# A change to a kernel

A Trainium2 kernel in Tile for eight cores. Each change is traced through the code before it is run; then its result is given, and at the end why.

## The inputs

From the reference program:

~~~python
D_MODEL = 4096
BATCH = 1
SEQ = 256
DEPTH = 1
CHUNK = 64
GMLP_BLOCK = 128
GMLP_WIDTH = D_MODEL // 2
GMLP_GROUP_DIM = 128
GMLP_GROUPS = GMLP_WIDTH // GMLP_GROUP_DIM
DN_WIDTH = D_MODEL // 2
DN_HEAD_DIM = 128
DN_HEADS = DN_WIDTH // DN_HEAD_DIM
CONV_WIDTH = 4
NORM_EPS = 1e-6
IN_SIZES = (GMLP_WIDTH, GMLP_WIDTH, GMLP_WIDTH, 3 * DN_WIDTH, DN_WIDTH, DN_HEADS, DN_HEADS, D_MODEL, D_MODEL)
N_IN_COLS = 3 * GMLP_WIDTH + 4 * DN_WIDTH + 2 * DN_HEADS + 2 * D_MODEL
kernel_name = "hybrid_gmlp_gated_deltanet_trunk"
_first_inputs = setup_float32
_narrow_inputs = setup_float32
~~~

The reference program's inputs, by name, type and shape, before any split over the cores:

~~~text
x: bfloat16 [1, 256, 4096]
norm_g: bfloat16 [1, 4096]
w_in: bfloat16 [1, 4096, 22560]
conv_w: bfloat16 [1, 4, 6144]
a_log: bfloat16 [1, 16]
dt_bias: bfloat16 [1, 16]
dn_norm_g: bfloat16 [1, 128]
ln_g: bfloat16 [1, 2048]
ln_b: bfloat16 [1, 2048]
w_s: bfloat16 [1, 16, 128, 128]
b_s: bfloat16 [1, 16, 128]
w_br_gmlp: bfloat16 [1, 2048, 4096]
w_br_dn: bfloat16 [1, 2048, 4096]
w_out: bfloat16 [1, 4096, 4096]
final_g: bfloat16 [4096]
~~~

## The kernel

This version passes the check below.

~~~python
import concourse.bass as bass
import concourse.tile as tile
from concourse import mybir
from contextlib import ExitStack
BF = mybir.dt.bfloat16
F32 = mybir.dt.float32
AF = mybir.ActivationFunctionType
OP = mybir.AluOpType
AX = mybir.AxisListType
ALL8 = ("core_a", "core_b", "hbm")
EPS = 1e-6
RG = [list(range(8))]
def input_shard_spec():
    return {
        "x": (None, None, ALL8),
        "norm_g": (None, ALL8),
        "w_s": (None, ALL8, None, None),
        "b_s": (None, ALL8, None),
        "ln_g": (None, ALL8),
        "ln_b": (None, ALL8),
        "a_log": (None, ALL8),
        "dt_bias": (None, ALL8),
        "w_br_gmlp": (None, None, ALL8),
        "w_br_dn": (None, None, ALL8),
        "w_out": (None, None, ALL8),
        "final_g": (ALL8,),
    }
def kernel(tc, ins, outs):
    nc = tc.nc
    out = outs[0]
    V, S, G, T = nc.vector, nc.scalar, nc.gpsimd, nc.tensor
    x = ins["x"][0]
    w_in = ins["w_in"][0]
    pid_v = nc.vector.partition_id()
    with ExitStack() as es:
        cst = es.enter_context(tc.sbuf_pool(name="cst", bufs=1))
        wp = es.enter_context(tc.sbuf_pool(name="wp", bufs=9))
        sb = es.enter_context(tc.sbuf_pool(name="sb", bufs=1))
        tmp_es = ExitStack()
        tmp = tmp_es.enter_context(tc.sbuf_pool(name="tmp", bufs=1))
        xp_es = ExitStack()
        xp = xp_es.enter_context(tc.sbuf_pool(name="xp", bufs=1))
        def rsqrt(out, ap, add):
            G.tensor_scalar(out=out, in0=ap, scalar1=add, scalar2=None, op0=OP.add)
            G.tensor_tensor(out=out, in0=out, in1=mhalf[:, 0:ap.shape[1]], op=OP.pow)
        def ag(dst, src):
            with tc.collective(replica_groups=RG, shared_outs=[dst], sems=1) as cc:
                inc = cc.remote_dma_broadcast_einops(dst, src, remote_sem=cc.sems[0], repeat="R p f -> S p R f")
                cc.wait_inc(cc.sems[0], inc, acquire=[dst])
        xs = sb.tile([128, 2, 512], BF, name="xs")
        xv = x.rearrange("(t p) d -> p t d", p=128)
        hT = [sb.tile([128, 8, 256], BF, name="hT%d" % j) for j in range(4)]
        mine = [xp.tile([128, 256], BF, name="mine%d" % j) for j in range(4)]
        part = xp.tile([128, 66], F32, name="part")
        part_all = xp.tile([128, 8, 66], F32, name="part_all")
        win = w_in.rearrange("(k p) c -> p k c", p=128)
        def hk(k):
            return hT[k % 4][:, k // 4, :]
        wA = []
        def load_wA(i):
            w = wp.tile([128, 4, 3, 256], BF, name="w", tag="w")
            k0 = 16 * (i % 2) + i // 2
            for n in range(4):
                if i == 1 and n == 0:
                    V.tensor_copy(w[0:1, n, 0, 0:1], mine[0][0:1, 0:1])
                nc.sync.dma_start(
                    out=w[:, n, :, :],
                    in_=win[:, k0 + 4 * n, 6144:12288].rearrange("p (s c) -> p s c", s=3)[:, :, bass.ds(pid * 256, 256)])
            wA.append(w)
        gk = cst.tile([128, 4], BF, name="gk")
        nc.sync.dma_start(out=gk[:], in_=ins["norm_g"].rearrange("o (k p) -> p (o k)", p=128))
        pid = nc.sync.partition_id()
        S.dma_start(out=xs[:, :, 0:128], in_=xv[:, :, 0:128])
        S.dma_start(out=xs[:, :, 128:512], in_=xv[:, :, 128:512])
        wba = cst.tile([128, 4, 32], BF, name="wba")
        pid_s = nc.scalar.partition_id()
        S.dma_start(out=wba[:], in_=win[:, bass.ds(pid_s * 4, 4), 14336:14368])
        cwt = cst.tile([24, 128], BF, name="cwt")
        alb = cst.tile([128, 2], BF, name="alb")
        dtb = cst.tile([128, 2], BF, name="dtb")
        def load_small():
            cw = ins["conv_w"][0]
            for s in range(3):
                for b in range(2):
                    nc.sync.dma_start(out=cwt[(s * 2 + b) * 4:(s * 2 + b) * 4 + 4, :],
                                      in_=cw[:, bass.ds(pid * 256 + (s * 2048 + b * 128), 128)])
            nc.sync.dma_start(out=alb[:], in_=ins["a_log"][0:1, :].broadcast_to([128, 2]))
            nc.sync.dma_start(out=dtb[:], in_=ins["dt_bias"][0:1, :].broadcast_to([128, 2]))
        def p_in(c0, nk, width, i, dyn):
            return lambda: win[:, i * nk:(i + 1) * nk, bass.ds(pid * dyn + c0, width)]
        def p_loc(src, i):
            v = src.rearrange("(k p) c -> p k c", p=128)
            return lambda: v[:, i * 8:(i + 1) * 8, :]
        PIECES = []
        for c0 in (12288, 4096, 2048, 0):
            PIECES += [((16, 256), p_in(c0, 16, 256, i, 256)) for i in range(2)]
        for c0 in (14368, 18464):
            PIECES += [((8, 512), p_in(c0, 8, 512, i, 512)) for i in range(4)]
        for src, n in ((ins["w_br_gmlp"][0], 2), (ins["w_br_dn"][0], 2), (ins["w_out"][0], 4)):
            PIECES += [((8, 512), p_loc(src, i)) for i in range(n)]
        loaded = []
        def load_to(n):
            while len(loaded) < min(n, len(PIECES)):
                (nk, width), src = PIECES[len(loaded)]
                w = wp.tile([128, nk, width], BF, name="w", tag="w")
                h = nk // 2 if not loaded else nk
                for k in range(0, nk, h):
                    nc.sync.dma_start(out=w[:, k:k + h, :], in_=src()[:, k:k + h, :])
                loaded.append(w)
        def wpiece(i, ahead=7):
            load_to(i + 1 + ahead)
            return loaded[i]
        man_es = ExitStack()
        man_es.enter_context(tc.manual_schedule(engines={mybir.EngineType.PE, mybir.EngineType.DVE}))
        man_io = ExitStack()
        man_io.enter_context(tc.manual_schedule(engines={mybir.EngineType.Pool, mybir.EngineType.SP}))
        warm = cst.tile([128, 256], BF, name="warm")
        V.memset(warm[:], 0.0)
        idb = cst.tile([128, 128], BF, name="idb")
        G.memset(idb[:], 0.0)
        G.affine_select(out=idb[:], in_=idb[:], compare_op=OP.not_equal, fill=1.0, base=0,
                        pattern=[[-1, 128]], channel_multiplier=1)
        mhalf = cst.tile([128, 8], F32, name="mhalf")
        G.memset(mhalf[:], -0.5)
        onesf = cst.tile([128, 128], F32, name="onesf")
        G.memset(onesf[:], 1.0)
        idf = cst.tile([128, 128], F32, name="idf")
        G.tensor_copy(idf[:], idb[:])
        gT = cst.tile([128, 4], F32, name="gT")
        cwT = cst.tile([128, 24], F32, name="cwT")
        rstd = cst.tile([128, 2], F32, name="rstd")
        rstdh = cst.tile([128, 2], F32, name="rstdh")
        RB = cst.tile([128, 256], F32, name="RB")
        cp = tmp.tile([128, 3, 2, 260], BF, name="cp")
        G.memset(cp[:, :, :, 0:4], 0.0)
        onesb = cst.tile([128, 128], BF, name="onesb")
        G.memset(onesb[:], 1.0)
        upf = cst.tile([128, 128], BF, name="upf")
        G.affine_select(out=upf[:], in_=onesb[:], compare_op=OP.is_ge, fill=0.0, base=0,
                        pattern=[[1, 128]], channel_multiplier=-1)
        slf = cst.tile([128, 128], BF, name="slf")
        G.affine_select(out=slf[:], in_=onesb[:], compare_op=OP.is_gt, fill=0.0, base=0,
                        pattern=[[-1, 128]], channel_multiplier=1)
        msk = cst.tile([128, 2, 128], F32, name="msk")
        G.affine_select(out=msk[:, 0, :], in_=onesf[:], compare_op=OP.is_gt, fill=0.0, base=0,
                        pattern=[[1, 128]], channel_multiplier=-1)
        lvl = cst.tile([128, 7, 128], BF, name="lvl")
        blk = cst.tile([128, 8, 128], BF, name="blk")
        def blocks(l):
            s = 1 << l
            nb = 128 // s
            v = blk[:, l, :].rearrange("p (b s) -> p b s", s=s)
            G.affine_select(out=v, in_=onesb[:].rearrange("p (b s) -> p b s", s=s), compare_op=OP.is_ge, fill=0.0,
                            base=0, pattern=[[-s, nb], [0, s]], channel_multiplier=1)
            G.affine_select(out=v, in_=v, compare_op=OP.is_ge, fill=0.0, base=s - 1,
                            pattern=[[s, nb], [0, s]], channel_multiplier=-1)
        psM = es.enter_context(tc.psum_pool(name="psM", bufs=4, reuse_waits="tile"))
        psD = es.enter_context(tc.psum_pool(name="psD", bufs=3, reuse_waits="tile"))
        psT = es.enter_context(tc.psum_pool(name="psT", bufs=1, reuse_waits="tile"))
        def dtile(shape, dt=F32):
            return psD.tile(shape, dt, name="dn", tag="dn")
        def mtile(shape, dt=F32):
            return psM.tile(shape, dt, name="mm", tag="mm")
        acc = {n: mtile([128, 2, 256]) for n in ("q", "k", "vd")}
        wm = psT.tile([128, 256], F32, name="pt", tag="pt")
        def warm_up(n):
            for i in range(n):
                T.matmul(wm[:], lhsT=warm[:, 0:128], rhs=warm[:], start=True, stop=True)
        def xpose(j):
            tp = dtile([128, 256], BF)
            for t in range(2):
                T.transpose(tp[:, t * 128:(t + 1) * 128], xs[:, t, j * 128:(j + 1) * 128], idb[:])
            V.tensor_scalar(out=mine[j][:], in0=tp[:], scalar1=gT[:, j:j + 1], scalar2=None, op0=OP.mult)
        def mmA(i0, i1):
            for i in range(i0, i1):
                for m, n in enumerate(("q", "k", "vd")):
                    for b in range(2):
                        T.matmul(acc[n][:, b, :], lhsT=wA[i // 4][:, i % 4, m, b * 128:(b + 1) * 128],
                                 rhs=hT[i // 8][:, i % 8, :], start=False, stop=i == 31,
                                 skip_group_check=True)
        def mmH(t):
            for i in range(4):
                for m, n in enumerate(("q", "k", "vd")):
                    for b in range(2):
                        T.matmul(acc[n][:, b, t * 128:(t + 1) * 128], lhsT=wA[0][:, i, m, b * 128:(b + 1) * 128],
                                 rhs=hT[0][:, i, t * 128:(t + 1) * 128], start=i == 0 and b == 0 and t == 0, stop=False,
                                 skip_group_check=True)
        def ba_part():
            accb = dtile([128, 2, 32])
            for j in range(4):
                for t in range(2):
                    T.matmul(accb[:, t, :], lhsT=mine[j][:, t * 128:(t + 1) * 128], rhs=wba[:, j, :],
                             start=j == 0 and t == 0, stop=j == 3, skip_group_check=True)
            V.tensor_copy(part[:, 2:66], accb[:].rearrange("p t c -> p (t c)"))
        def masks():
            V.tensor_copy(msk[:, 1, :], upf[:])
            V.tensor_copy(blk[:, 0, :], idf[:])
            V.tensor_copy(blk[:, 7, :], onesb[:])
            for l in range(7):
                V.tensor_tensor(out=lvl[:, l, :], in0=blk[:, l + 1, :], in1=blk[:, l, :], op=OP.subtract)
                V.tensor_tensor(out=lvl[:, l, :], in0=lvl[:, l, :], in1=msk[:, 0, :], op=OP.mult)
        def row_scales():
            V.tensor_reduce(out=rstd[:], in_=part_all[:, :, 0:2].rearrange("p r t -> p t r"), op=OP.add, axis=AX.X)
            rsqrt(rstd[:], rstd[:], EPS)
            rh = tmp.tile([128, 2], BF, name="rh")
            rp = tmp.tile([128, 2, 2], F32, name="rp")
            V.tensor_copy(rh[:], rstd[:])
            V.tensor_copy(rp[:, 0, :], rh[:])
            V.tensor_tensor(out=rp[:, 1, :], in0=rstd[:], in1=rp[:, 0, :], op=OP.subtract)
            dgr = tmp.tile([128, 2, 2, 128], BF, name="dgr")
            for m in range(2):
                for t in range(2):
                    V.tensor_scalar(out=dgr[:, m, t, :], in0=idb[:], scalar1=rp[:, m, t:t + 1], scalar2=None, op0=OP.mult)
            V.tensor_scalar(out=rstdh[:], in0=rstd[:], scalar1=0.5, scalar2=None, op0=OP.mult)
            return dgr
        beta = tmp.tile([128, 2, 2], F32, name="beta")
        gp = tmp.tile([128, 2, 4], BF, name="gp")
        gU = tmp.tile([128, 2, 4, 128], BF, name="gU")
        def decay_terms():
            ba = tmp.tile([128, 2, 2, 2], F32, name="ba")
            for t in range(2):
                for q in range(2):
                    V.tensor_reduce(out=ba[:, t, q, :],
                                    in_=part_all[:, :, bass.ds(pid_v * 2 + (2 + t * 32 + q * 16), 2)].rearrange("p r h -> p h r"),
                                    op=OP.add, axis=AX.X)
            ya = tmp.tile([128, 2, 2], F32, name="ya")
            yb = tmp.tile([128, 2, 2], F32, name="yb")
            gl = tmp.tile([128, 2, 2], F32, name="gl")
            ea = tmp.tile([128, 2], F32, name="ea")
            S.activation(out=ea[:], in_=alb[:], func=AF.Exp)
            for t in range(2):
                V.scalar_tensor_tensor(out=ya[:, t, :], in0=ba[:, t, 1, :], scalar=rstd[:, t:t + 1], in1=dtb[:],
                                       op0=OP.mult, op1=OP.add)
            V.scalar_tensor_tensor(out=yb[:], in0=ya[:], scalar=-1.0, in1=ya[:], op0=OP.mult, op1=OP.min)
            S.activation(out=yb[:], in_=yb[:], func=AF.Exp)
            S.activation(out=yb[:], in_=yb[:], func=AF.Ln, bias=1.0)
            for t in range(2):
                V.tensor_scalar(out=beta[:, t, :], in0=ba[:, t, 0, :], scalar1=rstd[:, t:t + 1], scalar2=None, op0=OP.mult)
            V.scalar_tensor_tensor(out=gl[:], in0=ya[:], scalar=0.0, in1=yb[:], op0=OP.max, op1=OP.add)
            for t in range(2):
                V.scalar_tensor_tensor(out=gl[:, t, :], in0=gl[:, t, :], scalar=-1.0, in1=ea[:], op0=OP.mult, op1=OP.mult)
            glf = gl[:].rearrange("p t h -> p (t h)")
            V.tensor_copy(gp[:, 0, :], glf)
            V.tensor_tensor(out=gp[:, 1, :], in0=glf, in1=gp[:, 0, :], op=OP.subtract)
            gpf = tmp.tile([128, 2, 4], F32, name="gpf")
            V.tensor_copy(gpf[:], gp[:])
            for m in range(2):
                for c in range(4):
                    V.tensor_scalar(out=gU[:, m, c, :], in0=upf[:], scalar1=gpf[:, m, c:c + 1], scalar2=None, op0=OP.mult)
        with tc.collective(replica_groups=RG, shared_outs=[h[:] for h in hT] + [part_all[:]], sems=6) as cc:
            def cast(n, dst, src):
                return cc.remote_dma_broadcast_einops(dst, src, remote_sem=cc.sems[n], repeat="R p f -> S p R f")
            def await_cast(n, inc, dst):
                cc.wait_inc(cc.sems[n], inc, acquire=[dst])
            warm_up(14)
            V.tensor_copy(gT[:], gk[:])
            xpose(0)
            incs = [cast(5 * t, hT[0][:, :, t * 128:(t + 1) * 128], mine[0][:, t * 128:(t + 1) * 128]) for t in range(2)]
            wm = psT.tile([128, 256], F32, name="pt", tag="pt")
            warm_up(6)
            for i in range(8):
                load_wA(i)
                if i == 4:
                    load_small()
            load_to(1)
            for t in range(2):
                await_cast(5 * t, incs[t], hT[0][:, :, t * 128:(t + 1) * 128])
            sqj = xp.tile([128, 512], BF, name="sqj")
            for t in range(2):
                S.activation(out=sqj[:], in_=xs[:, t, :], func=AF.Square, scale=1.0 / 64, accum_out=part[:, t:t + 1])
            mmH(0)
            xpose(1)
            mmH(1)
            inc = cast(1, hT[1][:], mine[1][:])
            blocks(1)
            blocks(2)
            await_cast(1, inc, hT[1][:])
            mmA(4, 8)
            xpose(2)
            inc = cast(2, hT[2][:], mine[2][:])
            for l in range(3, 7):
                blocks(l)
            await_cast(2, inc, hT[2][:])
            mmA(8, 16)
            xpose(3)
            inc3 = cast(3, hT[3][:], mine[3][:])
            mmA(16, 17)
            ba_part()
            inc4 = cast(4, part_all[:], part[:])
            await_cast(3, inc3, hT[3][:])
            await_cast(4, inc4, part_all[:])
            masks()
            mmA(17, 24)
            load_to(2)
            ws = cst.tile([128, 2, 128], BF, name="ws")
            nc.sync.dma_start(out=ws[:], in_=ins["w_s"][0].rearrange("g p q -> p g q"))
            bs = cst.tile([128, 2, 128], BF, name="bs")
            nc.sync.dma_start(out=bs[:], in_=ins["b_s"][0:1, :, :].broadcast_to([128, 2, 128]))
            lng = cst.tile([128, 256], BF, name="lng")
            lnb = cst.tile([128, 256], BF, name="lnb")
            nc.sync.dma_start(out=lng[:], in_=ins["ln_g"].partition_broadcast(128) if hasattr(ins["ln_g"], "partition_broadcast") else ins["ln_g"][0:1, :].broadcast_to([128, 256]))
            nc.sync.dma_start(out=lnb[:], in_=ins["ln_b"][0:1, :].broadcast_to([128, 256]))
            fg = cst.tile([128, 512], BF, name="fg")
            nc.sync.dma_start(out=fg[:], in_=ins["final_g"].rearrange("(o c) -> o c", o=1).broadcast_to([128, 512]))
            dng = cst.tile([128, 1], BF, name="dng")
            nc.sync.dma_start(out=dng[:], in_=ins["dn_norm_g"].rearrange("o e -> e o"))
            cw_ps = psT.tile([128, 24], BF, name="pt", tag="pt")
            T.transpose(cw_ps[:], cwt[:], idb[0:24, 0:24])
            V.tensor_copy(cwT[:], cw_ps[:])
            mmA(24, 30)
            dgr = row_scales()
            rb_ps = psT.tile([128, 2, 128], F32, name="pt", tag="pt")
            for m in range(2):
                T.matmul(rb_ps[:], lhsT=onesb[:], rhs=dgr[:, m, :, :], start=m == 0, stop=m == 1)
            S.copy(RB[:], rb_ps[:])
            decay_terms()
            mmA(30, 32)
        rbb = RB[:].unsqueeze(1).broadcast_to([128, 2, 256])
        man_io.close()
        xp_es.close()
        tmp2 = tmp_es.enter_context(tc.sbuf_pool(name="tmp2", bufs=1, reuse_waits="tile"))
        yd_all = sb.tile([128, 8, 512], BF, name="yd_all")
        szd = sb.tile([128, 2, 256], BF, name="szd")
        shared = {}
        def delta_net():
            cv = tmp2.tile([128, 3, 2, 256], F32, name="cv")
            sT = tmp2.tile([128, 3, 2, 256], BF, name="sT")
            def conv(i, n):
                V.tensor_tensor(out=cp[:, i, :, 4:260], in0=acc[n][:], in1=rbb, op=OP.mult)
                for b in range(2):
                    c0 = (i * 2 + b) * 4
                    V.tensor_scalar(out=cv[:, i, b, :], in0=cp[:, i, b, 4:260], scalar1=cwT[:, c0 + 3:c0 + 4], scalar2=None, op0=OP.mult)
                    for j in range(3):
                        V.scalar_tensor_tensor(out=cv[:, i, b, :], in0=cp[:, i, b, 1 + j:257 + j],
                                               scalar=cwT[:, c0 + j:c0 + j + 1], in1=cv[:, i, b, :], op0=OP.mult, op1=OP.add)
                S.activation(out=sT[:, i, :, :], in_=cv[:, i, :, :], func=AF.Silu)
            conv(1, "k")
            dt_ps = dtile([128, 4, 128])
            yield 2.9
            T.matmul(dt_ps[:], lhsT=slf[:], rhs=gU[:, 0, :, :], start=True, stop=False)
            T.matmul(dt_ps[:], lhsT=slf[:], rhs=gU[:, 1, :, :], start=False, stop=True)
            EM = tmp2.tile([128, 4, 2, 128], F32, name="EM")
            ex = tmp2.tile([128, 4, 128], F32, name="ex")
            S.activation(out=ex[:], in_=dt_ps[:], func=AF.Exp)
            for m in range(2):
                G.tensor_tensor(out=EM[:, :, m, :], in0=ex[:], in1=msk[:, m:m + 1, :].broadcast_to([128, 4, 128]), op=OP.mult)
            gc_ps = dtile([128, 2, 4])
            for i, tri in enumerate((upf, slf)):
                for m in range(2):
                    T.matmul(gc_ps[:, i, :], lhsT=tri[:], rhs=gp[:, m, :], start=i == 0 and m == 0, stop=m == 1,
                             skip_group_check=True)
            gam = tmp2.tile([128, 2, 4], F32, name="gam")
            S.activation(out=gam[:], in_=gc_ps[:], func=AF.Exp)
            S.activation(out=beta[:], in_=beta[:], func=AF.Tanh, scale=0.5)
            V.tensor_scalar(out=beta[:], in0=beta[:], scalar1=0.5, scalar2=0.5, op0=OP.mult, op1=OP.add)
            betaf = beta[:].rearrange("p t h -> p (t h)")
            tok = tmp2.tile([128, 3, 4, 128], BF, name="tok")
            def to_tok(i):
                tps = psT.tile([128, 4, 128], BF, name="pt", tag="pt")
                for t in range(2):
                    for h in range(2):
                        T.transpose(tps[:, t * 2 + h, :], sT[:, i, h, t * 128:(t + 1) * 128], idb[:])
                S.copy(tok[:, i, :, :], tps[:])
            conv(0, "q")
            yield 4.2
            to_tok(1)
            conv(2, "vd")
            yield 4.4
            to_tok(0)
            sq = tmp2.tile([128, 8, 128], F32, name="sq")
            tokf = tok[:].rearrange("p i c d -> p (i c) d")
            V.tensor_tensor(out=sq[:], in0=tokf[:, 0:8, :], in1=tokf[:, 0:8, :], op=OP.mult)
            rn = tmp2.tile([128, 8], F32, name="rn")
            V.tensor_reduce(out=rn[:], in_=sq[:], op=OP.add, axis=AX.X)
            rsqrt(rn[:], rn[:], EPS)
            rq, rk = rn[:, 0:4], rn[:, 4:8]
            V.tensor_scalar(out=rq, in0=rq, scalar1=128.0 ** -0.5, scalar2=None, op0=OP.mult)
            sc = tmp2.tile([128, 4, 4], F32, name="sc")
            V.tensor_tensor(out=sc[:, 0, :], in0=rk, in1=betaf, op=OP.mult)
            V.tensor_tensor(out=sc[:, 1, :], in0=rq, in1=gam[:, 0, :], op=OP.mult)
            V.tensor_tensor(out=sc[:, 2, :], in0=sc[:, 0, :], in1=gam[:, 0, :], op=OP.mult)
            V.tensor_tensor(out=sc[:, 3, :], in0=rk, in1=gam[:, 1, :], op=OP.mult)
            dg = tmp2.tile([128, 4, 4, 128], BF, name="dg")
            bv = tmp2.tile([128, 4, 128], BF, name="bv")
            kd = tmp2.tile([128, 2, 128], BF, name="kd")
            bgk = tmp2.tile([128, 2, 128], BF, name="bgk")
            kq = tmp2.tile([128, 4, 4, 128], BF, name="kq")
            LA = tmp2.tile([128, 4, 2, 128], BF, name="LA")
            for c in range(4):
                V.tensor_scalar(out=dg[:, c, 0, :], in0=idb[:], scalar1=rk[:, c:c + 1], scalar2=None, op0=OP.mult)
                V.tensor_scalar(out=dg[:, c, 1, :], in0=idb[:], scalar1=sc[:, 0, c:c + 1], scalar2=None, op0=OP.mult)
                V.tensor_scalar(out=dg[:, c, 2, :], in0=idb[:], scalar1=rq[:, c:c + 1], scalar2=None, op0=OP.mult)
                if c >= 2:
                    V.tensor_scalar(out=dg[:, c, 3, :], in0=idb[:], scalar1=sc[:, 1, c:c + 1], scalar2=None, op0=OP.mult)
            yield 4.4
            to_tok(2)
            yield 4.2
            for c in range(4):
                n = 4 if c >= 2 else 3
                yield 0.3
                kps = dtile([128, 4, 128])
                T.matmul(kps[:, 0:2, :], lhsT=tok[:, 1, c, :], rhs=dg[:, c, 0:2, :], start=True, stop=True)
                T.matmul(kps[:, 2:n, :], lhsT=tok[:, 0, c, :], rhs=dg[:, c, 2:n, :], start=True, stop=True, skip_group_check=True)
                S.copy(kq[:, c, 0:n, :], kps[:, 0:n, :])
                yield 1.3
                lps = dtile([128, 2, 128])
                T.matmul(lps[:], lhsT=kq[:, c, 0, :], rhs=kq[:, c, 1:3, :], start=True, stop=True)
                V.tensor_tensor(out=LA[:, c, :, :], in0=lps[:], in1=EM[:, c, :, :], op=OP.mult)
                V.tensor_scalar(out=bv[:, c, :], in0=tok[:, 2, c, :], scalar1=betaf[:, c:c + 1], scalar2=None, op0=OP.mult)
                if c < 2:
                    V.tensor_scalar(out=kd[:, c, :], in0=tok[:, 1, c, :], scalar1=sc[:, 3, c:c + 1], scalar2=None, op0=OP.mult)
                else:
                    V.tensor_scalar(out=bgk[:, c - 2, :], in0=tok[:, 1, c, :], scalar1=sc[:, 2, c:c + 1], scalar2=None, op0=OP.mult)
            BL = tmp2.tile([128, 6, 4, 128], BF, name="BL")
            TT = tmp2.tile([128, 2, 4, 128], BF, name="TT")
            TN = tmp2.tile([128, 2, 4, 128], BF, name="TN")
            XX = tmp2.tile([128, 4, 128], BF, name="XX")
            def lm(l):
                return lvl[:, l:l + 1, :].broadcast_to([128, 4, 128])
            V.tensor_tensor(out=XX[:], in0=LA[:, :, 0, :], in1=lm(0), op=OP.mult)
            V.tensor_tensor(out=TT[:, 0, :, :], in0=idb[:].unsqueeze(1).broadcast_to([128, 4, 128]), in1=XX[:], op=OP.subtract)
            for l in range(1, 7):
                V.tensor_tensor(out=BL[:, l - 1, :, :], in0=LA[:, :, 0, :], in1=lm(l), op=OP.mult)
            yield 3.0
            tps = psT.tile([128, 4, 128], BF, name="pt", tag="pt")
            for c in range(4):
                T.transpose(tps[:, c, :], TT[:, 0, c, :], idb[:])
            V.tensor_copy(TN[:, 0, :, :], tps[:])
            cur = 0
            for l in range(1, 7):
                yield 1.6
                xps = dtile([128, 4, 128])
                for c in range(4):
                    T.matmul(xps[:, c, :], lhsT=BL[:, l - 1, c, :], rhs=TN[:, cur, c, :], start=c == 0, stop=True, skip_group_check=True)
                XX = tmp2.tile([128, 4, 128], BF, name="XX")
                S.copy(XX[:], xps[:])
                yield 0.9
                if l < 6:
                    p1 = dtile([128, 4, 128])
                    for c in range(4):
                        T.matmul(p1[:, c, :], lhsT=TT[:, cur, c, :], rhs=XX[:, c, :], start=c == 0, stop=True, skip_group_check=True)
                    V.tensor_tensor(out=TN[:, 1 - cur, :, :], in0=TN[:, cur, :, :], in1=p1[:], op=OP.subtract)
                p2 = dtile([128, 4, 128])
                for c in range(4):
                    T.matmul(p2[:, c, :], lhsT=XX[:, c, :], rhs=TT[:, cur, c, :], start=c == 0, stop=True, skip_group_check=True)
                V.tensor_tensor(out=TT[:, 1 - cur, :, :], in0=TT[:, cur, :, :], in1=p2[:], op=OP.subtract)
                cur = 1 - cur
            TTf = TT[:, cur, :, :]
            yield 1.2
            kc_ps = dtile([128, 2, 128])
            u0_ps = dtile([128, 2, 128])
            for h in range(2):
                T.matmul(u0_ps[:, h, :], lhsT=TTf[:, h, :], rhs=bv[:, h, :], start=h == 0, stop=True, skip_group_check=True)
            W0 = tmp2.tile([128, 2, 128], BF, name="W0")
            S.copy(W0[:], u0_ps[:])
            for h in range(2):
                T.matmul(kc_ps[:, h, :], lhsT=bgk[:, h, :], rhs=TTf[:, 2 + h, :], start=h == 0, stop=True, skip_group_check=True)
            KC = tmp2.tile([128, 2, 128], BF, name="KC")
            V.tensor_scalar(out=KC[:], in0=kc_ps[:], scalar1=-1.0, scalar2=None, op0=OP.mult)
            yield 0.9
            s_ps = dtile([128, 2, 128])
            for h in range(2):
                T.matmul(s_ps[:, h, :], lhsT=kd[:, h, :], rhs=W0[:, h, :], start=h == 0, stop=True, skip_group_check=True)
            S1 = tmp2.tile([128, 2, 128], BF, name="S1")
            S.copy(S1[:], s_ps[:])
            yield 0.8
            w1_ps = dtile([128, 2, 128])
            for h in range(2):
                T.matmul(w1_ps[:, h, :], lhsT=TTf[:, 2 + h, :], rhs=bv[:, 2 + h, :], start=h == 0, stop=False, skip_group_check=True)
            for h in range(2):
                T.matmul(w1_ps[:, h, :], lhsT=KC[:, h, :], rhs=S1[:, h, :], start=False, stop=True, skip_group_check=True)
            W1 = tmp2.tile([128, 2, 128], BF, name="W1")
            S.copy(W1[:], w1_ps[:])
            yield 0.8
            o_ps = dtile([128, 4, 128])
            for h in range(2):
                T.matmul(o_ps[:, h, :], lhsT=LA[:, h, 1, :], rhs=W0[:, h, :], start=h == 0, stop=True, skip_group_check=True)
            for h in range(2):
                T.matmul(o_ps[:, 2 + h, :], lhsT=kq[:, 2 + h, 3, :], rhs=S1[:, h, :], start=False, stop=False, skip_group_check=True)
                T.matmul(o_ps[:, 2 + h, :], lhsT=LA[:, 2 + h, 1, :], rhs=W1[:, h, :], start=False, stop=True, skip_group_check=True)
            osb = tmp2.tile([128, 4, 128], F32, name="osb")
            S.copy(osb[:], o_ps[:])
            osq = tmp2.tile([128, 4, 128], F32, name="osq")
            V.tensor_tensor(out=osq[:], in0=osb[:], in1=osb[:], op=OP.mult)
            ro = tmp2.tile([128, 4], F32, name="ro")
            V.tensor_reduce(out=ro[:], in_=osq[:], op=OP.add, axis=AX.X)
            V.tensor_scalar(out=ro[:], in0=ro[:], scalar1=1.0 / 128, scalar2=None, op0=OP.mult)
            rsqrt(ro[:], ro[:], EPS)
            on = tmp2.tile([128, 4, 128], BF, name="on")
            for c in range(4):
                V.tensor_scalar(out=on[:, c, :], in0=osb[:, c, :], scalar1=ro[:, c:c + 1], scalar2=None, op0=OP.mult)
            yield 6.0
            ops_ = psT.tile([128, 2, 256], BF, name="pt", tag="pt")
            for t in range(2):
                for h in range(2):
                    T.transpose(ops_[:, h, t * 128:(t + 1) * 128], on[:, t * 2 + h, :], idb[:])
            ydT = sb.tile([128, 2, 256], BF, name="ydT")
            V.tensor_tensor(out=ydT[:], in0=ops_[:], in1=szd[:], op=OP.mult)
            ag(yd_all[:], ydT[:].rearrange("p a b -> p (a b)"))
        vg = sb.tile([128, 2, 256], BF, name="vg")
        bnst = sb.tile([128, 2, 6], F32, name="bnst")
        stat = sb.tile([128, 2, 2], F32, name="stat")
        st_all = sb.tile([128, 8, 4], F32, name="st_all")
        vl = sb.tile([128, 2, 256], BF, name="vl")
        gu = sb.tile([128, 2, 256], BF, name="gu")
        uz = sb.tile([128, 2, 256], BF, name="uz")
        ygT = sb.tile([128, 2, 256], BF, name="ygT")
        yg_all = sb.tile([128, 8, 512], BF, name="yg_all")
        gates = [sb.tile([128, 2, 512], BF, name="gt%d" % i) for i in range(2)]
        def seg_w(p0):
            ps = mtile([128, 2, 256])
            shared["ps"] = ps
            for i in range(2):
                w = wpiece(p0 + i)
                for k in range(16):
                    r = i * 16 + k
                    for b in range(2):
                        T.matmul(ps[:, b, :], lhsT=w[:, k, b * 128:(b + 1) * 128], rhs=hk(r),
                                 start=r == 0 and b == 0, stop=r == 31, skip_group_check=True)
                        yield 0.1313
        def filler():
            yield from seg_w(0)
            zs = sb.tile([128, 2, 256], F32, name="zs")
            V.tensor_tensor(out=zs[:], in0=shared["ps"][:], in1=rbb, op=OP.mult)
            S.activation(out=szd[:], in_=zs[:], func=AF.Silu)
            G.tensor_scalar(out=szd[:], in0=szd[:], scalar1=dng[:], scalar2=None, op0=OP.mult)
            tpw = psT.tile([128, 2, 128], BF, name="pt", tag="pt")
            for g in range(2):
                T.transpose(tpw[:, g, :], ws[:, g, :], idb[:])
            S.copy(wsT[:], tpw[:])
            G.memset(wsT[64:128, :, 0:64], 0.0)
            yield from seg_w(2)
            zg = sb.tile([128, 2, 256], F32, name="zs")
            V.tensor_tensor(out=zg[:], in0=shared["ps"][:], in1=rbb, op=OP.mult)
            S.activation(out=uz[:], in_=zg[:], func=AF.Silu)
            v_ps = mtile([128, 2, 256])
            for i in range(2):
                w = wpiece(4 + i)
                for k in range(16):
                    r = i * 16 + k
                    for t in range(2):
                        T.matmul(v_ps[:, t, :], lhsT=hk(r)[:, t * 128:(t + 1) * 128], rhs=w[:, k, :],
                                 start=r == 0 and t == 0, stop=r == 31, skip_group_check=True)
                        yield 0.1313
            for t in range(2):
                S.activation(out=vg[:, t, :], in_=v_ps[:, t, :], func=AF.Gelu, scale=rstd[:, t:t + 1])
                V.bn_stats(out=bnst[:, t, :], in_=vg[:, t, :])
                V.bn_aggr(out=stat[:, t, :], in_=bnst[:, t, :])
            n = 0
            for c in seg_w(6):
                n += 1
                yield c
                if n == 16:
                    ag(st_all[:], stat[:].rearrange("p a b -> p (a b)"))
            us = sb.tile([128, 2, 256], F32, name="zs")
            V.tensor_tensor(out=us[:], in0=shared["ps"][:], in1=rbb, op=OP.mult)
            S.activation(out=gu[:], in_=us[:], func=AF.Gelu)
            V.tensor_tensor(out=uz[:], in0=uz[:], in1=gu[:], op=OP.mult)
            n = 0
            for gi in range(2):
                gps = [mtile([128, 512]) for _ in range(2)]
                for i in range(4):
                    w = wpiece(8 + gi * 4 + i)
                    for k in range(8):
                        r = i * 8 + k
                        for t in range(2):
                            T.matmul(gps[t][:], lhsT=hk(r)[:, t * 128:(t + 1) * 128], rhs=w[:, k, :],
                                     start=r == 0, stop=r == 31)
                            n += 1
                            yield 0.2626
                            if n == 40:
                                norm_v()
                            if n == 84:
                                mix()
                for t in range(2):
                    S.activation(out=gates[gi][:, t, :], in_=gps[t][:], func=AF.Tanh, scale=rstdh[:, t:t + 1])
        wsT = sb.tile([128, 2, 128], BF, name="wsT")
        def norm_v():
            sr = sb.tile([128, 2, 2, 8], F32, name="sr")
            G.tensor_copy(sr[:], st_all[:].rearrange("p r (t s) -> p t s r", t=2))
            mu = sb.tile([128, 2], F32, name="mu")
            rl = sb.tile([128, 2], F32, name="rl")
            dm = sb.tile([128, 2, 8], F32, name="dm")
            def mean(out, v):
                for n in (4, 2):
                    G.tensor_tensor(out=v[:, :, 0:n], in0=v[:, :, 0:n], in1=v[:, :, n:2 * n], op=OP.add)
                G.tensor_tensor(out=out.unsqueeze(2), in0=v[:, :, 0:1], in1=v[:, :, 1:2], op=OP.add)
                G.tensor_scalar(out=out, in0=out, scalar1=0.125, scalar2=None, op0=OP.mult)
            G.tensor_copy(dm[:], sr[:, :, 0, :])
            mean(mu[:], dm[:])
            for t in range(2):
                G.tensor_scalar(out=dm[:, t, :], in0=sr[:, t, 0, :], scalar1=mu[:, t:t + 1], scalar2=None, op0=OP.subtract)
            G.tensor_tensor(out=dm[:], in0=dm[:], in1=dm[:], op=OP.mult)
            G.tensor_tensor(out=dm[:], in0=dm[:], in1=sr[:, :, 1, :], op=OP.add)
            mean(rl[:], dm[:])
            rsqrt(rl[:], rl[:], EPS)
            for t in range(2):
                G.tensor_scalar(out=vl[:, t, :], in0=vg[:, t, :], scalar1=mu[:, t:t + 1], scalar2=rl[:, t:t + 1],
                                op0=OP.subtract, op1=OP.mult)
                G.tensor_tensor(out=vl[:, t, :], in0=vl[:, t, :], in1=lng[:], op=OP.mult)
                G.tensor_tensor(out=vl[:, t, :], in0=vl[:, t, :], in1=lnb[:], op=OP.add)
        def mix():
            mx_ps = psT.tile([128, 2, 256], F32, name="pt", tag="pt")
            for g in range(2):
                for t in range(2):
                    T.matmul(mx_ps[:, g, t * 128:(t + 1) * 128], lhsT=vl[:, t, g * 128:(g + 1) * 128], rhs=wsT[:, g, :],
                             start=g == 0 and t == 0, stop=True, skip_group_check=True)
            mxb = sb.tile([128, 2, 2, 128], F32, name="mxb")
            V.tensor_tensor(out=mxb[:], in0=mx_ps[:].rearrange("p g (t q) -> p g t q", t=2),
                            in1=bs[:].unsqueeze(2).broadcast_to([128, 2, 2, 128]), op=OP.add)
            V.tensor_tensor(out=ygT[:], in0=mxb[:].rearrange("p g t q -> p g (t q)"), in1=uz[:], op=OP.mult)
            ag(yg_all[:], ygT[:].rearrange("p a b -> p (a b)"))
        fl = filler()
        def fill_for(us):
            while us > 0:
                c = next(fl, None)
                if c is None:
                    return
                us -= c
        for us_ in delta_net():
            fill_for(us_)
        fill_for(1e9)
        tmp_es.close()
        late = es.enter_context(tc.sbuf_pool(name="late", bufs=1, reuse_waits="tile"))
        man_es.close()
        man_es.enter_context(tc.manual_schedule(engines={mybir.EngineType.PE, mybir.EngineType.DVE,
                                                         mybir.EngineType.Activation, mybir.EngineType.Pool}))
        load_to(len(PIECES))
        wbr = [loaded[16:18], loaded[18:20]]
        wo = loaded[20:24]
        m_all = [late.tile([128, 8, 512], BF, name="m_all%d" % t) for t in range(2)]
        mg = late.tile([128, 2, 512], F32, name="mg")
        md = late.tile([128, 2, 512], F32, name="md")
        mb = late.tile([128, 2, 512], BF, name="mb")
        def branch(t, bi, lo=0, hi=16, yps=None):
            ya_, dst = ((yg_all, mg), (yd_all, md))[bi]
            if yps is None:
                yps = mtile([128, 512])
            for kk in range(lo, hi):
                T.matmul(yps[:], lhsT=ya_[:, kk // 2, (kk % 2) * 256 + t * 128:(kk % 2) * 256 + t * 128 + 128],
                         rhs=wbr[bi][kk // 8][:, kk % 8, :], start=kk == 0, stop=kk == 15)
            if hi == 16:
                V.scalar_tensor_tensor(out=dst[:, t, :], in0=gates[bi][:, t, :], scalar=1.0, in1=yps[:],
                                       op0=OP.add, op1=OP.mult)
                if bi == 1:
                    V.tensor_tensor(out=mb[:, t, :], in0=mg[:, t, :], in1=md[:, t, :], op=OP.add)
            return yps
        mT = [late.tile([128, 512], BF, name="mT%d" % t) for t in range(2)]
        def merge_t(t):
            mps = psT.tile([128, 4, 128], BF, name="pt", tag="pt")
            for b in range(4):
                T.transpose(mps[:, b, :], mb[:, t, b * 128:(b + 1) * 128], idb[:])
            V.tensor_copy(mT[t][:], mps[:].rearrange("p a b -> p (a b)"))
        def merge_ag(t):
            ag(m_all[t][:], mT[t][:])
        def proj(ps, t, k0, k1, c0, c1):
            for kk in range(k0, k1):
                T.matmul(ps, lhsT=m_all[t][:, kk // 4, (kk % 4) * 128:(kk % 4) * 128 + 128],
                         rhs=wo[kk // 8][:, kk % 8, c0:c1], start=kk == 0, stop=kk == 31)
        epst = late.tile([128, 1], F32, name="epst")
        V.memset(epst[:], EPS)
        rf = [late.tile([128, 1], F32, name="rf%d" % t) for t in range(2)]
        ov = [out[0, t * 128:(t + 1) * 128, :].rearrange("p (r c) -> p r c", r=8) for t in range(2)]
        cuts = ((0, 0, 384), (0, 384, 512), (1, 0, 256), (1, 256, 384), (1, 384, 512))
        rcv = [late.tile([128, 8, (c1 - c0) // 2 + 1], F32, name="rcv%d%d" % (t, c0)) for t, c0, c1 in cuts]
        def send(cc, ps, i):
            t, c0, c1 = cuts[i]
            n = c1 - c0
            yf = late.tile([128, n], F32, name="yf%d" % i)
            V.scalar_tensor_tensor(out=yf[:], in0=ps, scalar=0.5, in1=xs[:, t, c0:c1], op0=OP.mult, op1=OP.add)
            snd = late.tile([128, n // 2 + 1], F32, name="snd%d" % i)
            ysq = late.tile([128, n], BF, name="ysq%d" % i)
            S.activation(out=ysq[:], in_=yf[:], func=AF.Square, scale=1.0 / 64, accum_out=snd[:, n // 2:n // 2 + 1])
            V.tensor_tensor(out=snd[:, 0:n // 2].bitcast(BF), in0=yf[:], in1=fg[:, c0:c1], op=OP.mult)
            return cc.remote_dma_broadcast_einops(rcv[i][:], snd[:], remote_sem=cc.sems[i], repeat="R p f -> S p R f")
        def row_sum(i):
            ss = late.tile([128, 1], F32, name="ss%d" % i)
            n = rcv[i].shape[2]
            V.tensor_reduce(out=ss[:], in_=rcv[i][:, :, n - 1:n], op=OP.add, axis=AX.XY)
            return ss
        def scale_of(t, sums):
            acc = sums[0]
            for ss in sums[1:]:
                V.tensor_tensor(out=acc[:], in0=acc[:], in1=ss[:], op=OP.add)
            S.activation(out=rf[t][:], in_=acc[:], func=AF.Sqrt, bias=epst[:])
            V.reciprocal(rf[t][:], rf[t][:])
        fo = [late.tile([128, 8, 512], BF, name="fo%d" % t) for t in range(2)]
        def store(t, r0, r1, eng, act=()):
            rs_ = slice(r0, r1)
            for i in (4, 3, 2) if t else (1, 0):
                _, c0, c1 = cuts[i]
                src = rcv[i][:, rs_, 0:(c1 - c0) // 2].bitcast(BF)
                if i in act:
                    S.activation(out=fo[t][:, rs_, c0:c1], in_=src, func=AF.Copy, scale=rf[t][:])
                else:
                    V.tensor_scalar(out=fo[t][:, rs_, c0:c1], in0=src, scalar1=rf[t][:], scalar2=None, op0=OP.mult)
            eng.dma_start(out=ov[t][:, rs_, :], in_=fo[t][:, rs_, :])
        branch(0, 0)
        branch(0, 1)
        yp = branch(1, 0, 0, 8)
        merge_t(0)
        merge_ag(0)
        branch(1, 0, 8, 16, yp)
        branch(1, 1)
        with tc.collective(replica_groups=RG, shared_outs=[m_all[1][:]] + [r[:] for r in rcv], sems=6) as cc:
            def finish_piece(i):
                t, c0, c1 = cuts[i]
                p = mtile([128, c1 - c0])
                proj(p[:], t, 0, 32, c0, c1)
                incs.append(send(cc, p[:], i))
            incs = []
            po = mtile([128, 384])
            proj(po[:], 0, 0, 10, 0, 384)
            merge_t(1)
            inc = cc.remote_dma_broadcast_einops(m_all[1][:], mT[1][:], remote_sem=cc.sems[5], repeat="R p f -> S p R f")
            proj(po[:], 0, 10, 32, 0, 384)
            cc.wait_inc(cc.sems[5], inc, acquire=[m_all[1][:]])
            incs.append(send(cc, po[:], 0))
            finish_piece(1)
            p = mtile([128, 256])
            proj(p[:], 1, 0, 32, 0, 256)
            for i in range(2):
                cc.wait_inc(cc.sems[i], incs[i], acquire=[rcv[i][:]])
            scale_of(0, [row_sum(0), row_sum(1)])
            store(0, 0, 4, nc.sync)
            incs.append(send(cc, p[:], 2))
            finish_piece(3)
            finish_piece(4)
            store(0, 4, 8, nc.sync)
            sums = []
            for i in range(2, 5):
                cc.wait_inc(cc.sems[i], incs[i], acquire=[rcv[i][:]])
                sums.append(row_sum(i))
            scale_of(1, sums)
        store(1, 0, 1, nc.sync)
        store(1, 1, 4, nc.scalar, act=(4, 3))
        store(1, 4, 8, nc.sync, act=(4, 3))
        man_es.close()
~~~

## The check

Each version is built for the chip and then run in the instruction-level simulator with its race detector on. The run must end, and the outputs must be finite and agree with the reference within bounds. A version can fail by a data race, a semaphore race, a deadlock, NaN or inf, wrong values, a read of memory that it has not written, or a refusal by the build. The simulator fills memory that was never written with NaN and refuses most reads of bytes that still belong to an earlier tile. Tile gives a tile its slot at its first write; tiles of one tag take their slots in the order in which the code first writes them, while other ready work may be reordered; a deadlock over slots is found when the kernel is built.

## Change 1, to the kernel above

~~~diff
--- before.py
+++ after.py
@@ -178,8 +178,8 @@
                         T.matmul(acc[n][:, b, :], lhsT=wA[i // 4][:, i % 4, m, b * 128:(b + 1) * 128],
                                  rhs=hT[i // 8][:, i % 8, :], start=False, stop=i == 31,
                                  skip_group_check=True)
-        def mmH(t):
-            for i in range(4):
+        def mmH(t, i0, i1):
+            for i in range(i0, i1):
                 for m, n in enumerate(("q", "k", "vd")):
                     for b in range(2):
                         T.matmul(acc[n][:, b, t * 128:(t + 1) * 128], lhsT=wA[0][:, i, m, b * 128:(b + 1) * 128],
@@ -260,17 +260,17 @@
             warm_up(6)
             for i in range(8):
                 load_wA(i)
-                if i == 4:
-                    load_small()
+            load_small()
             load_to(1)
             for t in range(2):
                 await_cast(5 * t, incs[t], hT[0][:, :, t * 128:(t + 1) * 128])
             sqj = xp.tile([128, 512], BF, name="sqj")
             for t in range(2):
                 S.activation(out=sqj[:], in_=xs[:, t, :], func=AF.Square, scale=1.0 / 64, accum_out=part[:, t:t + 1])
-            mmH(0)
+            mmH(0, 0, 2)
             xpose(1)
-            mmH(1)
+            mmH(0, 2, 4)
+            mmH(1, 0, 4)
             inc = cast(1, hT[1][:], mine[1][:])
             blocks(1)
             blocks(2)
@@ -304,17 +304,16 @@
             nc.sync.dma_start(out=fg[:], in_=ins["final_g"].rearrange("(o c) -> o c", o=1).broadcast_to([128, 512]))
             dng = cst.tile([128, 1], BF, name="dng")
             nc.sync.dma_start(out=dng[:], in_=ins["dn_norm_g"].rearrange("o e -> e o"))
-            cw_ps = psT.tile([128, 24], BF, name="pt", tag="pt")
-            T.transpose(cw_ps[:], cwt[:], idb[0:24, 0:24])
-            V.tensor_copy(cwT[:], cw_ps[:])
             mmA(24, 30)
             dgr = row_scales()
             rb_ps = psT.tile([128, 2, 128], F32, name="pt", tag="pt")
             for m in range(2):
                 T.matmul(rb_ps[:], lhsT=onesb[:], rhs=dgr[:, m, :, :], start=m == 0, stop=m == 1)
             S.copy(RB[:], rb_ps[:])
-            decay_terms()
             mmA(30, 32)
+            cw_ps = psT.tile([128, 24], BF, name="pt", tag="pt")
+            T.transpose(cw_ps[:], cwt[:], idb[0:24, 0:24])
+            V.tensor_copy(cwT[:], cw_ps[:])
         rbb = RB[:].unsqueeze(1).broadcast_to([128, 2, 256])
         man_io.close()
         xp_es.close()
@@ -335,8 +334,22 @@
                                                scalar=cwT[:, c0 + j:c0 + j + 1], in1=cv[:, i, b, :], op0=OP.mult, op1=OP.add)
                 S.activation(out=sT[:, i, :, :], in_=cv[:, i, :, :], func=AF.Silu)
             conv(1, "k")
+            tok = tmp2.tile([128, 3, 4, 128], BF, name="tok")
+            def to_tok(i):
+                tps = psT.tile([128, 4, 128], BF, name="pt", tag="pt")
+                for t in range(2):
+                    for h in range(2):
+                        T.transpose(tps[:, t * 2 + h, :], sT[:, i, h, t * 128:(t + 1) * 128], idb[:])
+                S.copy(tok[:, i, :, :], tps[:])
+            conv(0, "q")
+            yield 4.9
+            to_tok(1)
+            decay_terms()
+            conv(2, "vd")
+            yield 4.4
+            to_tok(0)
             dt_ps = dtile([128, 4, 128])
-            yield 2.9
+            yield 3.6
             T.matmul(dt_ps[:], lhsT=slf[:], rhs=gU[:, 0, :, :], start=True, stop=False)
             T.matmul(dt_ps[:], lhsT=slf[:], rhs=gU[:, 1, :, :], start=False, stop=True)
             EM = tmp2.tile([128, 4, 2, 128], F32, name="EM")
@@ -354,19 +367,6 @@
             S.activation(out=beta[:], in_=beta[:], func=AF.Tanh, scale=0.5)
             V.tensor_scalar(out=beta[:], in0=beta[:], scalar1=0.5, scalar2=0.5, op0=OP.mult, op1=OP.add)
             betaf = beta[:].rearrange("p t h -> p (t h)")
-            tok = tmp2.tile([128, 3, 4, 128], BF, name="tok")
-            def to_tok(i):
-                tps = psT.tile([128, 4, 128], BF, name="pt", tag="pt")
-                for t in range(2):
-                    for h in range(2):
-                        T.transpose(tps[:, t * 2 + h, :], sT[:, i, h, t * 128:(t + 1) * 128], idb[:])
-                S.copy(tok[:, i, :, :], tps[:])
-            conv(0, "q")
-            yield 4.2
-            to_tok(1)
-            conv(2, "vd")
-            yield 4.4
-            to_tok(0)
             sq = tmp2.tile([128, 8, 128], F32, name="sq")
             tokf = tok[:].rearrange("p i c d -> p (i c) d")
             V.tensor_tensor(out=sq[:], in0=tokf[:, 0:8, :], in1=tokf[:, 0:8, :], op=OP.mult)
@@ -392,7 +392,7 @@
                 V.tensor_scalar(out=dg[:, c, 2, :], in0=idb[:], scalar1=rq[:, c:c + 1], scalar2=None, op0=OP.mult)
                 if c >= 2:
                     V.tensor_scalar(out=dg[:, c, 3, :], in0=idb[:], scalar1=sc[:, 1, c:c + 1], scalar2=None, op0=OP.mult)
-            yield 4.4
+            yield 4.0
             to_tok(2)
             yield 4.2
             for c in range(4):
@@ -402,7 +402,7 @@
                 T.matmul(kps[:, 0:2, :], lhsT=tok[:, 1, c, :], rhs=dg[:, c, 0:2, :], start=True, stop=True)
                 T.matmul(kps[:, 2:n, :], lhsT=tok[:, 0, c, :], rhs=dg[:, c, 2:n, :], start=True, stop=True, skip_group_check=True)
                 S.copy(kq[:, c, 0:n, :], kps[:, 0:n, :])
-                yield 1.3
+                yield 1.8 if c == 0 else 1.3
                 lps = dtile([128, 2, 128])
                 T.matmul(lps[:], lhsT=kq[:, c, 0, :], rhs=kq[:, c, 1:3, :], start=True, stop=True)
                 V.tensor_tensor(out=LA[:, c, :, :], in0=lps[:], in1=EM[:, c, :, :], op=OP.mult)
~~~

### Trace

1. The hunks, in order.
 - `mmH(t)` becomes `mmH(t, i0, i1)`: the three `acc` banks, `wA[0]`, `hT[0]`.
 - `load_small()` moves behind all eight `load_wA`: SP DMAs into `cwt`, `alb`, `dtb`. `mmH(0)` is split around `xpose(1)`, which uses one `dn` PSUM tile and `mine[1]`.
 - `cw_ps` (tag `pt`, one slot), its transpose and the copy into `cwT` move behind `mmA(30, 32)`. `decay_terms()` leaves the collective block.
 - In `delta_net`, `tok`, `to_tok`, `conv(0, "q")`, `to_tok(1)`, `conv(2, "vd")` and `to_tok(0)` move in front of `dt_ps`. `decay_terms()` now stands after `to_tok(1)`. Some yields change.
 - The old copies of those lines are deleted. Later yields become 4.0 and 1.8 or 1.3.

2. The `mmH` split. Does the start flag still fire exactly once per bank? `start=i == 0 and b == 0 and t == 0` is true for i=0, b=0 in `mmH(0, 0, 2)`, once for each of q, k, vd. Each `acc` is 2·256·4 = 2048 bytes, one whole bank. i=2, 3 in `mmH(0, 2, 4)` and all of `mmH(1, 0, 4)` run without the flag. For t=1 the columns 128 to 255 have clear bits, so their first write overwrites and later ones add, as the Trainium skill's PSUM page states. The transposes of `xpose(1)` go to a `dn` tile in another bank, so they do not clear these bits. The trips cover i=0..3 for both t. This closes.

3. `load_small()` later. Do the `wp` slots or a reader suffer? Eight `wA` tiles and the first piece from `load_to(1)` fill the nine slots; `load_small` writes `cst` tiles only. `cwt` is read by the later transpose, and `alb` and `dtb` by `decay_terms()`, all after the writes in code. Tile supplies the waits. This closes.

4. `cw_ps`. Is `cwT` written before `conv(1, "k")` reads it, and does the one `pt` slot rotate? Order on the tag: `rb_ps` is written by two matmuls and read by `S.copy(RB[:], rb_ps[:])`; then `cw_ps` is written by the PE after `mmA(30, 32)` and read by `V.tensor_copy(cwT[:], cw_ps[:])`. That copy precedes the first `conv` on the manually ordered DVE. The next `pt` writer is `to_tok(1)` or the filler's `tpw`, and both follow. The slot is freed by reads that wait on nothing later, so this closes.

5. Filler interleaving. `seg_w(0)` yields 64 times 0.1313 = 8.4. The first yield 4.9 takes 38 matmuls, then come `to_tok(1)`, `decay_terms()` and `conv(2, "vd")`; the yield 4.4 uses up the remaining 26 and reaches `tpw`. `tps` of `to_tok(1)` is freed by `S.copy(tok[:, 1, :, :], ...)`, which depends on `conv(1, "k")` only. `tpw` is freed by `S.copy(wsT[:], tpw[:])`. `to_tok(0)` is third. `sT[:, 0]` comes from `conv(0, "q")`, in front of that yield. No ring appears among these.

6. `decay_terms()` products. `gp`, `gU` and `beta` are tiles of `tmp`, which closes only at `tmp_es.close()`. First uses: `gU` in the `dt_ps` matmuls, `gp` in `gc_ps`, `beta` in the Tanh. All stand after the new call. `rstd` is in `cst`, and `pid_v` is still a DVE value. The outputs close.

7. `decay_terms()` inputs. It reads `part_all[:, :, bass.ds(pid_v * 2 + ..., 2)]`, four `V.tensor_reduce` reads for t, q in {0,1}. Where does `part_all` live? `part_all = xp.tile([128, 8, 66], F32, ...)`: in pool `xp`. And `xp_es.close()` stands before `delta_net` is even defined, after the collective block. In the version before, `decay_terms()` ran before that close. Now all four reads come after it.

8. Who takes those bytes? The next pool is `tmp2`, opened directly after the close with `reuse_waits="tile"`, so its tiles wait for the earlier tiles whose bytes they take. Bytes per partition in `xp`: four `mine` 2048, `part` 264, `part_all` 8·66·4 = 2112, `sqj` 1024, total 5448 before padding. The first tile of `tmp2` is `cv`, 3·2·256·4 = 6144 bytes, then `sT` with 3072. If `tmp2` starts where `xp` did, `cv` alone spans the whole old pool, so wherever `part_all` lay inside it, `cv` covers it. The exact placement is not printed; opening at the top of a stack of pools right after the close supports it.

9. Order on the DVE. `manual_schedule` holds PE and DVE in code order; `man_io.close()` releases Pool and SP only, and `man_es` stays open until the filler is done. Code order on DVE is:
 - `conv(1, "k")`: `V.tensor_scalar(out=cv[:, 1, b, :], ...)`, the first write of `cv`;
 - `conv(0, "q")`, writing `cv[:, 0, ...]`;
 - `decay_terms()`: `V.tensor_reduce(... in_=part_all ...)`.
 Could the DVE run the reduces first? The manual order excludes it.

10. Consequence. A tile's release depends on all its accessors, so the release of `part_all` depends on the four reduces. `cv` gets its slot at its first write, which must wait for that release. The write is in front of the reduces on the DVE, so it waits for instructions that stand behind it in the same ordered queue. That is a ring over a slot, found at build. If instead the release were fixed at the close, the reduces would read bytes owned by `cv`, a stale-tile read; or a use after close could be rejected outright. All three outcomes come from the same line.

11. Remaining places. The moved `tok` and `to_tok` are defined before use, and only one definition is left. `dt_ps` is first written after its yield, with three `dn` slots. `ba`, `ya`, `yb`, `gl`, `ea` and `gpf` are now first written while `tmp2` is open, but `tmp` is still open. `yield 1.8 if c == 0 else 1.3` parses as a conditional value. No fault here.

12. Weighing. The one fault is the read of `part_all` after `xp_es.close()`, behind the first write of `cv`. With release tied to all accessors and a fixed DVE order, a slot deadlock at build is the expected first failure. A stale-tile read, or an outright refusal, is the second possibility. A pass would need `tmp2` to avoid the bytes of `part_all`, which the sizes make unlikely.

Verdict before the run: it deadlocks (chance of passing: 8 in 100).

### Result

The version deadlocked.

~~~text
concourse.bass_interp.DeadlockException: Deadlock detected!
Tile w_803 (needed by I-804, InstDMACopy from kernel.py::108) is waiting for a slot of tag 'w' (without tag= or offset=, a tile's tag is its name) of pool 'wp' (bufs=9); all of that tag's slots are held by w_500, w_626, w_628, w_630, w_632, w_634, w_636, w_670, w_762.
If the tiles on a line above must be live at the same time, raise bufs= for their tag or give some of them another tag.
Core 0, ins I-584, BassTilePoolBoundary (release boundary of pool xp) from kernel.py::319 deadlocked waiting for instruction I-687, InstTensorReduce from kernel.py::223 to complete in instruction I-584
Core 0, ins I-584, BassTilePoolBoundary (release boundary of pool xp) from kernel.py::319 deadlocked waiting for instruction I-688, InstTensorReduce from kernel.py::223 to complete in instruction I-584
Core 0, ins I-584, BassTilePoolBoundary (release boundary of pool xp) from kernel.py::319 deadlocked waiting for instruction I-1832, BassTileRelease from test.py::541 to start in instruction I-584
Core 0, ins I-585, BassTilePoolBoundary (alloc boundary of pool tmp2) from kernel.py::320 deadlocked waiting for instruction I-584, BassTilePoolBoundary (release boundary of pool xp) from kernel.py::319 to start in instruction I-585
Core 0, ins I-605, InstTensorScalarPtr from kernel.py::331 deadlocked waiting for instruction I-585, BassTilePoolBoundary (alloc boundary of pool tmp2) from kernel.py::320 to complete in instruction I-605
Core 0, ins I-606, InstTensorScalarPtr from kernel.py::333 deadlocked waiting for instruction I-585, BassTilePoolBoundary (alloc boundary of pool tmp2) from kernel.py::320 to complete in instruction I-606
Core 0, ins I-606, InstTensorScalarPtr from /
~~~

## Trying a fix

Steps 7 to 10 found it: `xp`'s release boundary I-584 waits for reduces I-687 and I-688, while I-605 and I-606 wait through `tmp2`'s boundary I-585. `w_803` is likely downstream. `part_all` needs a pool outliving `decay_terms()`: `tmp`, keeping the later call.

~~~diff
--- before.py
+++ after.py
@@ -53,5 +53,5 @@
         mine = [xp.tile([128, 256], BF, name="mine%d" % j) for j in range(4)]
         part = xp.tile([128, 66], F32, name="part")
-        part_all = xp.tile([128, 8, 66], F32, name="part_all")
+        part_all = tmp.tile([128, 8, 66], F32, name="part_all")
         win = w_in.rearrange("(k p) c -> p k c", p=128)
         def hk(k):
~~~

`tmp` closes only after the filler, so the release of `xp` no longer depends on the late reduces and `cv` can be written. `tmp` grows by 2112 bytes per partition beside `tmp2`; a count of the printed pools gives about 200,000 bytes, under 208 KiB. `late` opens after `tmp` closes and gains nothing. The remaining risk is a hidden slot order fault among `pt`, `dn` and `w`, which the count does not show. Chance of passing: 88 in 100.

The patched version passed the check.

The run confirms the pool of `part_all` as the fault: one changed declaration passes with the late `decay_terms()` kept (the patched version was not run on a chip). It cures the fault and adds no order. The run does not show the byte count or the reading of `w_803`, marked likely. The patch gives up the early reuse of 2112 bytes per partition; the four reduces alone could instead stand ahead of `xp_es.close()`.

## Why change 1 failed

The rule, from the message: a pool's release boundary waits for late readers of its tiles, and the alloc boundary of the next pool on its bytes waits for that release. The ring closes in the code, since `manual_schedule` keeps the DVE in code order and puts the writes of `cv` ahead of the reduces. Before the change, `decay_terms()` stood inside the collective block, ahead of `xp_es.close()`, so every read of `part_all` preceded both boundaries.

On a chip. The build stops while the instructions are being ordered, so no program exists and nothing reaches a chip.

The trace in hindsight. The forecast was right. Steps 7, 9 and 10 decided it: the late read of `part_all`, the fixed DVE order, the wait on release. Step 5's count holds: 37 · 0.1313 = 4.858 and 38 · 0.1313 = 4.989, so the yield of 4.9 takes 38 matmuls, and the next yield of 4.4 covers 34, more than the 26 left. Step 4 says that the reads "wait on nothing later" without tracing it in full; the patched version passes with that order unchanged. Step 8 rested on a guess at placement; the result settles that the boundary between the pools carries the wait, so step 10's wait of `cv` runs through it. Step 10 left three outcomes open; the deadlock settles the first.

To carry over. When a call moves past the close of a pool, list every tile it reads, its helper's reads included, and check whether any belongs to that pool. The next pool on the closed pool's bytes then waits for that read, and the wait closes into a ring where the next pool's first writes stand ahead of the read on a manually ordered engine.
